# A change to a kernel

A Trainium2 kernel in raw Bass. Each change is traced through the code before it is run; then its result is given, and at the end why.

## The inputs

From the reference program:

~~~python
D_MODEL = 1024
BATCH = 1
SEQ = 256
DEPTH = 2
DEC_BATCH = 8
DEC_SEQ = 1
PAST_LEN = 2048
PAGE_SIZE = 128
N_HEADS = 4
HEAD_DIM = 64
GROUP_W = N_HEADS * HEAD_DIM
A_Q_LORA = 256
A_KV_LORA = 128
A_NOPE = 64
A_ROPE = 32
A_V = HEAD_DIM
ROPE_THETA = 10000.0
B_PATTERNS = ((128, 1), (512, 4), (2048, 16))
B_WIN_MAX = 2048
C_DK = HEAD_DIM
C_DV = HEAD_DIM
D_DK = 128
D_DV = HEAD_DIM
CHUNK = 64
Q_BLOCK = 128
D_FF = 2816
EPS = 1e-6
NEG_BIG = -1e30
MLA_SCALE = 1.0 / math.sqrt(A_NOPE + A_ROPE)
B_SCALE = 1.0 / math.sqrt(HEAD_DIM)
IN_WIDTHS = (A_Q_LORA, A_KV_LORA, A_ROPE,
             GROUP_W, GROUP_W, GROUP_W,
             N_HEADS * C_DK, N_HEADS * C_DK, N_HEADS * C_DV, N_HEADS, N_HEADS, N_HEADS * C_DV,
             N_HEADS * D_DK, N_HEADS * D_DK, N_HEADS * D_DV, N_HEADS * D_DV)
N_IN = sum(IN_WIDTHS)
kernel_name = 'hybrid_mla_dilated_mlstm_hgrn2_step'
~~~

The reference program's inputs, by name, type and shape:

~~~text
x_prompt: float32 [1, 256, 1024]
x_sample: float32 [8, 1, 1024]
cache_mla_latent: float32 [2, 160, 128, 128]
cache_mla_krope: float32 [2, 160, 128, 32]
cache_swa_k: float32 [2, 8, 2048, 4, 64]
cache_swa_v: float32 [2, 8, 2048, 4, 64]
state_mlstm_C: float32 [2, 8, 4, 64, 64]
state_mlstm_n: float32 [2, 8, 4, 64]
state_mlstm_m: float32 [2, 8, 4]
state_hgrn_S: float32 [2, 8, 4, 128, 64]
page_table: int32 [8, 16]
g_ffn1: float32 [2, 1024]
w1_gate: float32 [2, 1024, 2816]
w1_up: float32 [2, 1024, 2816]
w1_down: float32 [2, 2816, 1024]
g_mix: float32 [2, 1024]
w_in: float32 [2, 1024, 3752]
a_gq: float32 [2, 256]
a_wuq: float32 [2, 256, 384]
a_gqn: float32 [2, 64]
a_gqr: float32 [2, 32]
a_gkv: float32 [2, 128]
a_gkr: float32 [2, 32]
a_wukv: float32 [2, 128, 512]
a_gkn: float32 [2, 64]
b_gq: float32 [2, 64]
b_gk: float32 [2, 64]
c_bi: float32 [2, 4]
c_bf: float32 [2, 4]
c_gout: float32 [2, 256]
d_lb_logits: float32 [2, 512]
d_gout: float32 [2, 256]
w_out: float32 [2, 1024, 1024]
g_ffn2: float32 [2, 1024]
w2_gate: float32 [2, 1024, 2816]
w2_up: float32 [2, 1024, 2816]
w2_down: float32 [2, 2816, 1024]
~~~

## The kernel

This version passes the check below. Parts that the changes do not touch are left out, as marked.

~~~python
import concourse.bass as bass
from concourse import mybir
from contextlib import ExitStack
D_MODEL, SEQ, DEPTH, DEC, PAST, PAGE = 1024, 256, 2, 8, 2048, 128
H, HD, GW = 4, 64, 256
QL, KVL, NOPE, ROPE, DK = 256, 128, 64, 32, 128
D_FF, EPS = 2816, 1e-6
PATTERNS = ((128, 1), (512, 4), (2048, 16))
P = 128
NT = SEQ + DEC
KC = D_MODEL // P
FT = D_FF // P
BLK = 3
ROWS = (P, P, DEC)
QKW = NOPE + ROPE
PAGES = PAST // PAGE
NPAT = len(PATTERNS)
W_B, W_C, W_I, W_O = QL + KVL + ROPE, QL + KVL + ROPE + 3 * GW, QL + KVL + ROPE + 6 * GW, QL + KVL + ROPE + 6 * GW + 2 * H
W_DQ = W_O + GW
W_DF, W_DI, W_DG = W_DQ + H * DK, W_DQ + 2 * H * DK, W_DQ + 2 * H * DK + GW
N_IN = W_DG + GW
CQ, CKV, CKR, BQ, BK, BV = 0, QL, QL + KVL, W_B, W_B + GW, W_B + 2 * GW
MQ, MK, MV = W_C, W_C + GW, W_C + 2 * GW
DI, GATE = MV + GW, MV + 2 * GW
TMW = GATE + 2 * GW
SLABS = [(0, W_B, CQ), (BQ, 2 * GW, BQ), (BV, GW, BV), (MQ, 2 * GW, MQ), (MV, GW + 2 * H, MV),
         (W_O, GW, GATE), (W_DQ, H * DK, None), (W_DF, H * DK, None), (W_DI, GW, DI), (W_DG, GW, GATE + GW)]
OUT_SLABS = [(0, 3), (3, 3), (6, 2)]
NG = FT // 2
ND = KC
FFN_SLABS = NG + ND
MIX_SLABS = len(SLABS) + len(OUT_SLABS)
RING = 3
LAYER_SLABS = 2 * FFN_SLABS + MIX_SLABS
assert LAYER_SLABS % RING == 0
SLOT = 2 * KC * 2 * P
G_Q, G_KV, G_KR, G_BQ, G_BK = 0, QL, QL + KVL, QL + KVL + ROPE, QL + KVL + ROPE + HD
G_QN = G_BK + HD
G_QR, G_KN = G_QN + NOPE, G_QN + NOPE + ROPE
G_OUT = G_KN + NOPE
G_N = G_OUT + 2 * GW
LEVELS = [128, 64, 32, 16, 8, 4, 2, 1]
K_ID = 0
K_AADD = P
K_BADD = K_AADD + 3 * P
K_BMUL = K_BADD + 3 * P
K_WM = K_BMUL + 3 * P
K_LV = K_WM + 3 * P
K_SELH = K_LV + (len(LEVELS) - 1) * P
K_SELJ = K_SELH + H * P
K_COS = K_SELJ + 32
K_SIN = K_COS + BLK * ROPE // 2
K_N = K_SIN + BLK * ROPE // 2
X_MQ, X_MK, X_MV, X_DI, X_CO, X_DG, X_QD, X_F, X_K, X_I, X_LF = 0, 64, 128, 192, 256, 320, 384, 512, 640, 768, 769
X_N = 770
A_SCALE, B_SCALE, M_SCALE, D_SCALE = (NOPE + ROPE) ** -0.5, HD ** -0.5, HD ** -0.5, DK ** -0.5
X_MIN = -43.0
RING_LAT = 2 * RING - 1
K_SLOTS = 2
KR_RING = range(3, 7)
RUNS = 8
N_STORE = 8
N_PSTATE = 4
N_SSTATE = 3 * 4 + 1
N_SCRATCH = 11
QUADS = 4
CREDIT = 2
OUT_CREDIT = 3
RMAX = bass.bass_isa.ReduceOp.max
def tickets():
    out = []
    for n, (_, _, col) in enumerate(SLABS):
        if col is None:
            out += [(n, "head", h) for h in range(H)]
        else:
            out += [(n, "rows", b) for b in range(BLK)]
        if n == 4:
            out += [(n, "gate", 0), (n, "gate", 1)]
    return out
TICKETS = tickets()
NTK = len(TICKETS)
def build(nc, t):
    f32 = mybir.dt.float32
    ACT, ALU, AX = mybir.ActivationFunctionType, mybir.AluOpType, mybir.AxisListType
    MUL, ADD, SUB, MAX, MIN = ALU.mult, ALU.add, ALU.subtract, ALU.max, ALU.min
    ctx = ExitStack()
    with ctx:
        def sb(name, shape, dt=f32):
            return ctx.enter_context(nc.sbuf_tensor(name, shape, dt))
        made = {}
        def sem(name):
            if name not in made:
                made[name] = ctx.enter_context(nc.semaphore(name))
            return made[name]
# ... lines 95 to 98 left out
        TM = sb("TM", [P, BLK, TMW])
# ... lines 100 to 138 left out
        sst = sb("sst", [P, 10])
        decs = sb("decs", [P, 9, (PAGES + 1) * H])
        SB = sb("SB", [P, DEC, NPAT, H])
        jq = sb("jq", [P, 2 * 16 + 3 * 32])
        nst = sb("nst", [P, 16])
        red = sb("red", [P, 2 * HD + 1])
        HS = sb("HS", [32, 2, HD])
        vT = sb("vT", [P, 2, DEC])
        bsum = sb("bsum", [P, DEC, 2, H])
        U = sb("U", [P, 8968])
        def cut(buf, at, *shape):
            n = 1
            for d in shape:
                n *= d
            v = buf[:, at:at + n]
            if len(shape) == 1:
                return v
            names = "abcd"[:len(shape)]
            return v.rearrange("p (" + " ".join(names) + ") -> p " + " ".join(names), **dict(zip(names[1:], shape[1:])))
# ... lines 158 to 160 left out
        QT = cut(U, 0, H, SEQ)
        KT = cut(U, 1024, H, SEQ)
        pairT = cut(U, 2048, 4, 2, SEQ)
        S = cut(U, 4096, H, 3 * P)
        PT = cut(U, 5632, H, 3 * P)
        WT = cut(U, 7168, H, 3 * P)
        CGS = cut(U, 8704, H, HD + 1)
# ... lines 168 to 180 left out
        ATD = cut(U, 0, H, 3, P)
        HCD = cut(U, 2048, 2, 2 * H, HD)
        QP = [cut(U, 3072, H, SEQ), cut(hf, 0, H, SEQ)]
        KP = [cut(U, 4096, H, SEQ), cut(U, 5120, H, SEQ)]
        KE = cut(U, 5120, 2, H, DK)
        TMPD = cut(U, 6144, H, 2, P)
        DGS = cut(U, 6144, H, HD)
        E2 = cut(U, 7168, H, SEQ)
        SM = cut(U, 7168, 3, H, DK)
        sqo = cut(U, 3072, 2, 2 * H, HD)
        QD = cut(actf, 0, H, NT)
        FD = cut(actf, H * NT, H, NT)
        KD = cut(actf, 2 * H * NT, H, NT)
# ... lines 194 to 198 left out
        CG = cut(hf, 0, KC, NT)
        latU = cut(U, 0, DEC - RING_LAT, PAGES, KVL)
        def lat(b):
            if b >= RING_LAT:
                return latU[:, b - RING_LAT]
            return cut(ring[:, (FFN_SLABS + len(SLABS) + b // 2) % RING, :], (b % 2) * PAGES * KVL, PAGES, KVL)
        latT = cut(TM[:, 0, :], 0, PAGES, P)
        SQ = cut(TM[:, 1, :], 0, 4, GW)
        krT = cut(TM[:, 1, :], 4 * GW, 4 * P)
        part = cut(TM[:, 1, :], 4 * GW + 4 * P, KVL)
        rsk = decs[:, 0, :]
        num, ssq, SA, PA = (decs[:, 1 + 2 * i:3 + 2 * i, :] for i in range(4))
        VB = cut(U, 0, DEC, NPAT, GW)
        Qbc = cut(U, 6144, DEC, GW)
        SI = cut(U, 8192, X_N)
        KB = cut(hf, 0, K_SLOTS, NPAT, GW)
# ... lines 215 to 219 left out
        STC = cut(actf, 0, 16, HD)
        STD = cut(actf, 1024, 32, HD)
        OUTER = cut(actf, 3072, 32, HD)
        banks = ctx.enter_context(nc.psum_tensor("bank", [P, 8 * 512], f32))
        ps = [banks[:, 512 * i:512 * (i + 1)] for i in range(8)]
        page_pairs = [banks[:, 512 * i:512 * (i + 2)].rearrange("p (k n) -> p k n", k=2) for i in (4, 6)]
        def bank(i, rows, *shape):
            return cut(ps[i], 0, *shape)[0:rows]
# ... lines 228 to 232 left out
        def kr(b):
            w = PAGES * ROPE
            if b in KR_RING:
                return cut(ring[:, (FFN_SLABS + len(SLABS) + RING - 1) % RING, :], PAGES * KVL + (b - KR_RING[0]) * w, w)
            return {0: cut(actf, FT * NT - w, w), 1: rp[:, :, :].rearrange("p a n -> p (a n)")[:, 0:w],
                    2: sg[:, :, :].rearrange("p a n -> p (a n)")[:, 0:w], DEC - 1: cut(U, 6144, w)}[b]
        def rep(ap, at, n):
            shape = list(ap.shape)
            return ap.unsqueeze(at).broadcast_to(shape[:at] + [n] + shape[at:])
# ... lines 242 to 245 left out
        def slab_arrived(eng, l, n, more=0):
            eng.wait_ge(loaded[n % RING], (l * (LAYER_SLABS // RING) + more + (n // RING + 1)) * 32)
        def settled(eng):
            eng.sem_inc(sem("settled"), 1)
        block = ctx.enter_context(nc.Block())
        @block.sync
        def _(sp):
# ... lines 253 to 255 left out
            for j in range(RUNS):
                sp.dma_start(pidx[j * PAGES:(j + 1) * PAGES, DEPTH, :], t["page_table"].rearrange("o (b g) -> g (o b)", b=DEC),
                             allow_slow_non_contiguous=True).then_inc(sem("constants_loaded"), 16)
            for dst, name in ((cst, "constants"), (gcols, "g_col"), (lbx, "lb_col"), (cbias, "c_bias")):
# ... lines 260 to 263 left out
                def gate_up(j, n):
                    dst = ring[:, n % RING, :].rearrange("p (g c n) -> p g c n", g=2, c=KC)
                    sp.dma_start(dst[:, 0], gate[:, :, bass.ds(j * (2 * P), 2 * P)]).then_inc(loaded[n % RING], 16)
                    sp.dma_start(dst[:, 1], up[:, :, bass.ds(j * (2 * P), 2 * P)]).then_inc(loaded[n % RING], 16)
                def down_tile(m, n):
                    dst = ring[:, n % RING, 0:FT * P].rearrange("p (c n) -> p c n", c=FT)
                    for k in range(0, FT, FT // 2):
                        sp.dma_start(dst[:, k:k + FT // 2], down[:, k:k + FT // 2, bass.ds(m * P, P)])\
                            .then_inc(loaded[n % RING], 16)
# ... lines 273 to 296 left out
                def halves(src, c, w, n):
                    dst = ring[:, n % RING, 0:KC * w].rearrange("p (c n) -> p c n", c=KC)
                    for k in range(0, KC, KC // 2):
                        sp.dma_start(dst[:, k:k + KC // 2], src[:, k:k + KC // 2, c:c + w]).then_inc(loaded[n % RING], 16)
# ... lines 301 to 336 left out
            def gather_latents(b):
                pool.indirect_dma_start(lat(b).rearrange("p g c -> p (g c)"), None, lat_runs,
                                        bass.IndirectOffsetOnAxis(ap=pidx[:, DEPTH, b:b + 1], axis=0)).then_inc(pages_loaded[b], 16)
            def gather_rotary(b):
                pool.indirect_dma_start(kr(b), None, kr_runs,
                                        bass.IndirectOffsetOnAxis(ap=pidx[:, DEPTH, b:b + 1], axis=0)).then_inc(pages_loaded[b], 16)
            def shift(l, f):
                n = (PAST - 1) * GW
                for b in range(DEC // 2):
                    pool.wait_ge(sem("ffn_tiles"), l * (2 * FT) + (f * FT + 5 * b + 1 + CREDIT))
                    for x in ("k", "v"):
                        src = t[f"cache_swa_{x}"][bass.ds(l, 1)].rearrange("a b t w -> (a b) (t w)")
                        dst = t[f"s_swa_{x}"][bass.ds(l, 1)].rearrange("a b t w -> (a b) (t w)")
                        i = f * (DEC // 2) + b
                        pool.dma_start(dst[i:i + 1, 0:n].rearrange("a (q n) -> (a q) n", q=64),
                                       src[i:i + 1, GW:GW + n].rearrange("a (q n) -> (a q) n", q=64))\
                            .then_inc(sem("window_shifted"), 16)
            qd, fd, kd = (jq[:, 32 + 32 * g:64 + 32 * g] for g in range(3))
            q, k = jq[:, 0:16], jq[:, 16:32]
            def state_d_decay(l):
                pool.drain()
                pool.wait_ge(sem("state_m"), l + 1)
                pool.tensor_tensor(OUTER, rep(kd, 2, HD), rep(SI[:, X_DI:X_DI + HD], 1, 32), MUL)
                pool.tensor_tensor(STD, STD, rep(fd, 2, HD), MUL)
            def state_d_products(l):
                pool.drain()
                pool.tensor_tensor(STD, STD, OUTER, ADD)
                pool.drain()
                pool.tensor_tensor(OUTER, STD, rep(qd, 2, HD), MUL).then_inc(sem("state_d_products"), 1)
            def state_c_decay(l):
                pool.drain()
                pool.wait_ge(sem("state_exp"), l + 1)
                settled(pool)
                pool.tensor_scalar(k, k, sst[:, 8:9], M_SCALE, MUL, MUL)
                pool.tensor_scalar(cut(actf, 0, 1024), cut(actf, 0, 1024), sst[:, 7:8], None, MUL)
                pool.tensor_scalar(nst[:, :], nst[:, :], sst[:, 7:8], None, MUL)
            def state_c_products(l):
                pool.drain()
                pool.wait_ge(sem("state_d_summed"), l + 1)
                settled(pool)
                O16 = OUTER[:, 0:16, :]
                pool.tensor_tensor(O16, rep(k, 2, HD), rep(SI[:, X_MV:X_MV + HD], 1, 16), MUL)
                pool.tensor_tensor(nst[:, :], nst[:, :], k, ADD)
                pool.drain()
                pool.tensor_tensor(STC, STC, O16, ADD)
                pool.tensor_tensor(k, nst[:, :], q, MUL)
                pool.drain()
                pool.tensor_tensor(O16, STC, rep(q, 2, HD), MUL).then_inc(sem("states_updated"), 1)
# ... lines 385 to 416 left out
                def level_decays(i):
                    half = LEVELS[i]
                    n = SEQ // (2 * half)
                    mid = max(half - 1, 0)
                    for h in range(H):
                        fv, dv = (v.rearrange("p (n s) -> p n s", n=n) for v in (FD[:, h, 0:SEQ], D1v[:, h, :]))
                        last = pool.tensor_tensor(dv, fv, rep(fv[:, :, mid], 2, 2 * half), SUB)
                    last.then_inc(sem("level_diff"), 1)
# ... lines 425 to 517 left out
        def _(act):
# ... lines 519 to 525 left out
            def inverse_roots(dst, src, widths):
                for a, b, w in widths:
                    act.activation(dst[:, a:b], src[:, a:b], ACT.Ln, bias=eps[0:dst.shape[0], :], scale=1.0 / w)
                act.drain()
                lo, hi = widths[0][0], widths[-1][1]
                return act.activation(dst[:, lo:hi], dst[:, lo:hi], ACT.Exp, scale=-0.5)
            def norm(l, k):
                act.wait_ge(sem("mean_square"), l * 3 + (k + 1))
                inverse_roots(rstd, bank(6, P, NT), [(0, NT, D_MODEL)]).then_inc(sem("rstd_ready"), 1)
            def sigmoid(dst, src):
                act.activation(dst, src, ACT.Exp, scale=-1.0)
                act.drain()
                act.activation(dst, dst, ACT.Ln, bias=1.0)
                act.drain()
                return act.activation(dst, dst, ACT.Exp, scale=-1.0)
            def ffn(l, f):
                with act.Fori(0, FT // 2) as j:
                    for q in range(2):
                        act.wait_ge(sem("gate_up_out"), l * (2 * FT) + j * 2 + (f * FT + q + 1))
                        act.activation(sg[:, q, :], bank(2 * q, P, NT), ACT.Exp, scale=-1.0).then_inc(sem("gate_exp"), 1)
# ... lines 546 to 564 left out
            def softmax_exp(l, a):
                act.wait_ge(sem("scores_shifted"), l * 2 + (a + 1))
                act.activation(S[:, :, :], S[:, :, :], ACT.Exp).then_inc(sem("scores_exp"), 1)
                for h in range(H):
                    act.wait_ge(sem("probs_turned"), (l * 2 + a) * H + (h + 1))
                    act.copy(PT[:, h, :], bank(4 + h, P, 3 * P)).then_inc(sem("probs_copied"), 1)
            with act.Fori(0, DEPTH) as l:
# ... lines 572 to 650 left out
                act.activation(CG[0:H, 2, :], CG[0:H, 2, :], ACT.Ln, bias=1.0).then_inc(sem("mgate_log"), 1)
                act.wait_ge(sem("mweights"), l + 1)
                act.activation(WT[:, :, :], WT[:, :, :], ACT.Exp, scale=-1.0)
                act.activation(wd[:, :, :], wd[:, :, :], ACT.Exp, scale=-1.0)
                act.activation(emt[:, :, :], gT[:, 2:4, :], ACT.Exp, scale=-1.0).then_inc(sem("mweights_exp"), 1)
                for i, half in enumerate(LEVELS):
                    if i:
                        act.wait_ge(sem("level_ready"), l * len(LEVELS) + i)
                    act.wait_ge(sem("level_diff"), l * len(LEVELS) + (i + 1))
                    if half > 1:
                        dv, ev = (v.rearrange("p h (n r s) -> p (h n) r s", r=2, s=half) for v in (D1v, E1v))
                        act.activation(ev[:, :, 0, :], dv[:, :, 0, :], ACT.Exp, scale=-1.0)
                        act.activation(ev[:, :, 1, :], dv[:, :, 1, :], ACT.Exp).then_inc(sem("level_exp"), 1)
                    else:
                        act.activation(E1v, D1v, ACT.Exp)
                        act.activation(E2[:, :, :], D1v, ACT.Exp, scale=-1.0).then_inc(sem("level_exp"), 1)
                act.wait_ge(sem("levels_done"), l + 1)
                for h in range(H):
                    last = act.activation(E1v[:, h, :], FD[:, h, 0:SEQ], ACT.Exp, scale=-1.0, bias=FD[:, h, SEQ - 1:SEQ])
                last.then_inc(sem("end_exp"), 1)
                act.wait_ge(sem("end_turned"), l + 1)
                for i in range(2):
                    act.copy(KE[:, i], bank(6 + i, P, H, DK))
                for i in range(3):
                    last = act.copy(SM[0:DEC, i], bank(i, DEC, H, DK))
                last.then_inc(sem("end_copied"), 1)
                act.wait_ge(sem("row_squares"), l * 4 + 3)
                inverse_roots(rs, st, [(0, 16, HD)]).then_inc(sem("row_roots"), 1)
                for i in range(4):
                    act.wait_ge(sem("mixed_out"), l * 4 + (i + 1))
                    act.copy(o_T[:, 4 + i, 0:SEQ], bank(4 + i, P, SEQ)).then_inc(sem("mixed_turned"), 1)
                act.wait_ge(sem("rows_stored"), (l + 1) * 16 * N_STORE)
                def copy_pages(b, c):
                    act.wait_ge(sem("lat_turned"), (l * DEC + b) * 4 + (c + 1))
                    act.copy(latT[:, 4 * c:4 * c + 4, :], bank(c % 2, P, 4, P)).then_inc(sem("lat_copied"), 1)
                def roots(b):
                    act.wait_ge(sem("page_taken"), (l * DEC + b + 1) * PAGES)
                    inverse_roots(rsk, ssq[:, b % 2, :], [(0, PAGES * H, NOPE)]).then_inc(sem("page_roots"), 1)
                def exps(b):
                    act.wait_ge(sem("latent_shifted"), l * DEC + (b + 1))
                    act.activation(PA[:, b % 2, :], SA[:, b % 2, :], ACT.Exp, scale=A_SCALE).then_inc(sem("latent_exp"), 1)
                    if b == 3:
                        act.wait_ge(sem("state_m"), l + 1)
                        act.activation(sst[:, 7:10], sst[:, 4:7], ACT.Exp).then_inc(sem("state_exp"), 1)
                copy_pages(0, 0)
                for b in range(DEC):
                    for c in range(4):
                        if c < 3:
                            copy_pages(b, c + 1)
                        elif b + 1 < DEC:
                            copy_pages(b + 1, 0)
                        if c == 2:
                            act.wait_ge(sem("kr_turned"), l * DEC + (b + 1))
                            act.copy(krT, bank(2, P, 4 * P)).then_inc(sem("kr_copied"), 1)
                        for g in range(4 * c, 4 * c + 4, 2):
                            n = (l * DEC + b) * PAGES + g
                            act.wait_ge(sem("page_out"), n + 2)
                            act.activation(SQ[:, g % 4:g % 4 + 2, :], page_pairs[g // 2 % 2][:, :, 0:GW], ACT.Square)\
                                .then_inc(sem("page_squared"), 2)
                        if b and c == 0:
                            roots(b - 1)
                        if b > 1 and c == 1:
                            exps(b - 2)
                roots(DEC - 1)
                exps(DEC - 2)
                exps(DEC - 1)
                act.wait_ge(sem("oA_out"), l + 1)
                for i in range(2):
                    last = act.copy(o_T[:, i, :], bank(4 + i, P, NT))
                last.then_inc(sem("oA_copied"), 1)
                for i in range(4):
                    act.wait_ge(sem("q_spread"), l * 4 + (i + 1))
                    last = act.copy(Qbc[:, 2 * i:2 * i + 2, :], bank(i, P, 2, GW))
                last.then_inc(sem("q_spread_copied"), 1)
                act.wait_ge(sem("vnew_turned"), l + 1)
                act.copy(wmx[:, 1, :], bank(6, P, DEC * H))
                act.copy(vT[:, :, :], bank(7, P, 2, DEC)).then_inc(sem("vnew_copied"), 1)
                act.wait_ge(sem("row_squares"), l * 4 + 4)
                inverse_roots(rs[0:32], st[0:32], [(0, 2, HD)]).then_inc(sem("row_roots"), 1)
                act.wait_ge(sem("states_turned"), l + 1)
                for g in range(2):
                    for h in range(H):
                        src = cut(ps[4 + g], 0, DEC, H)[0:HD, :, h]
                        last = act.copy(o_T[HD * (h % 2):HD * (h % 2) + HD, 4 + 2 * g + h // 2, SEQ:NT], src)
                last.then_inc(sem("states_copied"), 1)
                act.wait_ge(sem("window_shifted_max"), l + 1)
                act.activation(SB[:, :, :, :], SB[:, :, :, :], ACT.Exp, scale=B_SCALE)
                act.activation(wmx[:, 3, :], wmx[:, 3, :], ACT.Exp, scale=B_SCALE).then_inc(sem("window_exp"), 1)
                norm(l, 2)
                ffn(l, 1)
            for b in range(BLK):
                for g in range(2):
                    i = 2 * b + g
                    act.wait_ge(sem("y_out"), i + 1)
                    act.copy(xin[0:ROWS[b], b, g * 512:g * 512 + 512], bank(i, ROWS[b], 512)).then_inc(sem("y_turned"), 1)
        @block.vector
        def _(dve):
# ... lines 748 to 759 left out
            last.then_inc(sem("page_runs_ready"), 1)
            dve.tensor_reduce(lbt[:, 0, :], lbx[:, :, :].rearrange("p l h -> p h l"), AX.X, MAX)
            dve.drain()
            dve.tensor_tensor(lbs[:, :, H:2 * H], lbx[:, :, :], rep(lbt[:, 0, :], 1, DEPTH), SUB).then_inc(sem("lb_shifted"), 1)
            dve.wait_ge(sem("lb_exp"), 1)
            dve.tensor_reduce(lbt[:, 0, :], lbs[:, :, 0:H].rearrange("p l h -> p h l"), AX.X, ADD)
            dve.drain()
            dve.reciprocal(lbt[:, 1, :], lbt[:, 0, :])
# ... lines 768 to 784 left out
            def norm(l, k):
                dve.wait_ge(sem("rstd_ready"), l * 3 + (k + 1))
                for c in range(KC):
                    dve.scalar_tensor_tensor(h_T[:, c, :], x_T[:, c, :], gcol[:, k * KC + c:k * KC + c + 1], rstd[:, :],
                                             MUL, MUL).then_inc(sem("h_ready"), 1)
            def ffn(l, f):
                with dve.Fori(0, FT // 2) as j:
                    for q in range(2):
                        dve.wait_ge(sem("gate_exp"), l * (2 * FT) + j * 2 + (f * FT + q + 1))
                        dve.tensor_scalar(sg[:, q, :], sg[:, q, :], 1.0, None, ADD)
                        dve.drain()
                        dve.reciprocal(sg[:, q, :], sg[:, q, :])
                        dve.drain()
                        dve.tensor_tensor(sg[:, q, :], sg[:, q, :], bank(2 * q, P, NT), MUL)
                        dve.drain()
                        dve.tensor_tensor(act_T[:, bass.ds(j * 2 + q, 1), :].rearrange("p a t -> p (a t)"), sg[:, q, :],
                                          bank(2 * q + 1, P, NT), MUL).then_inc(sem("ffn_tiles"), 1)
            def stream(l, k, factor):
                for m in range(KC):
                    dve.wait_ge(sem("stream_out"), l * (3 * KC) + (k * KC + m + 1 + OUT_CREDIT))
                    dve.scalar_tensor_tensor(x_T[:, m, :], bank(4 + m % 2, P, NT), factor, x_T[:, m, :], MUL, ADD)\
                        .then_inc(sem("stream_added"), 1)
                    dve.drain()
                    dve.tensor_tensor(sqx[:, :] if m else ssum[:, :], x_T[:, m, :], x_T[:, m, :], MUL)
                    dve.drain()
                    if m:
                        last = dve.tensor_tensor(ssum[:, :], ssum[:, :], sqx[:, :], ADD)
                last.then_inc(sem("squares_ready"), 1)
            def gain(at, w, *reps):
                g = gains[:, at:at + w]
                for n in reversed(reps):
                    g = rep(g, 1, n)
                return g
            def rope(x, c, s, tmp):
                dve.tensor_tensor(tmp[0], x[0], c, MUL)
                dve.tensor_tensor(tmp[1], x[1], s, MUL)
                dve.tensor_tensor(tmp[2], x[0], s, MUL)
                dve.tensor_tensor(tmp[3], x[1], c, MUL)
                dve.drain()
                dve.tensor_tensor(x[0], tmp[0], tmp[1], SUB)
                return dve.tensor_tensor(x[1], tmp[2], tmp[3], ADD)
            def softmax(l, a, scale, mask, times):
# ... lines 827 to 832 left out
                for i in range(2):
                    dve.tensor_reduce(mxs[:, i, :], tiles[i], AX.X, MAX)
                dve.drain()
                for i in range(2):
# ... lines 837 to 842 left out
                for i in range(2):
                    dve.tensor_reduce(mxs[:, i, :], tiles[i], AX.X, ADD)
                dve.drain()
                dve.reciprocal(mxs[:, :, :], mxs[:, :, :])
# ... lines 847 to 850 left out
            def latent_rows(l):
# ... lines 852 to 854 left out
                dve.drain()
                dve.tensor_reduce(st[:, 0:3], sq1[:, :, CQ:CKV], AX.X, ADD)
                dve.tensor_reduce(st[:, 3:6], sq1[:, :, CKV:CKR], AX.X, ADD)
                dve.tensor_reduce(st[:, 6:9], sq1[:, :, CKR:BQ], AX.X, ADD)
                dve.tensor_reduce(st[:, 9:33].rearrange("p (b g) -> p b g", b=BLK),
                                  sq1[:, :, BQ:BV].rearrange("p b (g d) -> p b g d", d=HD), AX.X, ADD)\
                    .then_inc(sem("row_squares"), 1)
                dve.wait_ge(sem("row_roots"), l * 4 + 1)
# ... lines 863 to 876 left out
            def latent_qk(l):
# ... lines 878 to 881 left out
                for at, v in ((0, sq2[:, :, :, 0:NOPE]), (12, sq2[:, :, :, NOPE:]), (24, sq3)):
                    last = dve.tensor_reduce(st[:, at:at + 12].rearrange("p (b h) -> p b h", b=BLK), v, AX.X, ADD)
                last.then_inc(sem("row_squares"), 1)
                dve.wait_ge(sem("row_roots"), l * 4 + 2)
# ... lines 886 to 902 left out
                dve.drain()
                dve.tensor_reduce(nst1[:, 0, :], qk[s], AX.X, ADD)
                dve.drain()
                dve.tensor_tensor(nsm[:, 0], rep(nst1[:, 0, :], 1, DEC), rep(ident[s, 0:DEC], 2, H), MUL)\
                    .then_inc(sem("qk_final"), 1)
            def output_gates(l):
                dve.wait_ge(sem("w_in_copied"), (l + 1) * NTK)
                dve.tensor_scalar(E1g, TM[:, :, GATE:TMW], X_MIN, None, MAX).then_inc(sem("gates_bounded"), 1)
                dve.wait_ge(sem("gates_sigmoid"), l + 1)
                dve.tensor_copy(TM[:, :, GATE:GATE + GW], E1g[:, :, 0:GW])
                dve.tensor_tensor(TM[:, :, GATE + GW:], TM[:, :, GATE + GW:], E1g[:, :, GW:], MUL)
                dve.drain()
                dve.tensor_tensor(TM[:, :, GATE:], TM[:, :, GATE:], gain(G_OUT, 2 * GW, BLK), MUL)
            def mlstm(l):
                dve.wait_ge(sem("w_in_out"), (l + 1) * NTK)
                r = slice(0, H)
                T = slice(0, SEQ)
# ... lines 920 to 1010 left out
            def hgrn(l):
# ... lines 1012 to 1028 left out
                dve.drain()
                dve.tensor_reduce(st[:, 0:16].rearrange("p (b h) -> p b h", b=2), sqo, AX.X, ADD).then_inc(sem("row_squares"), 1)
                dve.wait_ge(sem("row_roots"), l * 4 + 3)
                dve.tensor_tensor(HCD, HCD, rep(rs[:, 0:16].rearrange("p (b h) -> p b h", b=2), 3, HD), MUL)
# ... lines 1033 to 1035 left out
            def context(l, b):
                dve.wait_ge(sem("ctx_out"), l * DEC + (b + 1))
                t0, t1 = (cut(dtmp[:, i, :], 0, H) for i in range(2))
                new = PA[:, b % 2, PAGES * H:]
                dve.tensor_tensor(t0, ps[3][:, 132:136], new, ADD)
                dve.tensor_scalar(t1, new, latn[:, SEQ + b:SEQ + b + 1], None, MUL)
                dve.drain()
                dve.reciprocal(t0, t0)
                dve.tensor_tensor(t1, t1, ps[3][:, 128:132], ADD)
                dve.drain()
                dve.tensor_tensor(ctxT[:, :, SEQ + b], t1, t0, MUL).then_inc(sem("ctx_done"), 1)
            def take_values(l, b):
                dve.wait_ge(sem("values_out"), l * DEC + (b + 1))
                dve.tensor_copy(part, ps[3][:, 0:KVL]).then_inc(sem("values_taken"), 1)
            def latent_scores(l, b):
                K = PAGES * H
                dve.wait_ge(sem("page_roots"), l * DEC + (b + 1))
                dve.tensor_tensor(SA[:, b % 2, 0:K], num[:, b % 2, 0:K], rsk[:, 0:K], MUL)
                dve.drain()
                dve.wait_ge(sem("kr_scores"), l * DEC + (b + 1))
                dve.tensor_tensor(SA[:, b % 2, 0:K], SA[:, b % 2, 0:K], ps[2][:, 0:K], ADD).then_inc(sem("kr_taken"), 1)
                dve.drain()
                dve.tensor_reduce(lmx[:, 0, :], SA[:, b % 2, 0:K].rearrange("p (g h) -> p h g", h=H), AX.X, MAX)\
                    .then_inc(sem("latent_max"), 1)
            def latent_shift(l, b):
                K = PAGES * H
                dve.wait_ge(sem("latent_max_all"), l * DEC + (b + 1))
                new = nsA[:, b * H:b * H + H]
                dve.tensor_tensor(lmx[:, 2, :], lmx[:, 1, :], new, MAX)
                dve.drain()
                dve.tensor_tensor(SA[:, b % 2, K:], new, lmx[:, 2, :], SUB)
                sv = SA[:, b % 2, 0:K].rearrange("p (g h) -> p g h", h=H)
                dve.tensor_tensor(sv, sv, rep(lmx[:, 2, :], 1, PAGES), SUB).then_inc(sem("latent_shifted"), 1)
            def latent_sum(l, b):
                dve.wait_ge(sem("latent_exp"), l * DEC + (b + 1))
                dve.tensor_reduce(lsum[:, :], PA[:, b % 2, 0:PAGES * H].rearrange("p (g h) -> p h g", h=H), AX.X, ADD)\
                    .then_inc(sem("latent_summed"), 1)
            def latent_samples(l):
                dve.memset(ps[3][:, 0:KVL], 0.0).then_inc(sem("values_cleared"), 1)
                for b in range(DEC):
                    for g in range(0, PAGES, 2):
                        n = (l * DEC + b) * PAGES + g
                        c = GW + b * H
                        dve.wait_ge(sem("page_squared"), n + 2)
                        dve.tensor_reduce(ssq[:, b % 2, g * H:g * H + 2 * H], SQ[:, g % 4:g % 4 + 2, :].rearrange(
                            "p k (h d) -> p (k h) d", h=H), AX.X, ADD)
                        dve.tensor_copy(num[:, b % 2, g * H:g * H + 2 * H].rearrange("p (k h) -> p k h", k=2),
                                        page_pairs[g // 2 % 2][:, :, c:c + H]).then_inc(sem("page_taken"), 2)
                        if g == 2:
                            if b > 1:
                                latent_shift(l, b - 2)
                            if b:
                                latent_scores(l, b - 1)
                        if g == 4 and b > 2:
                            context(l, b - 3)
                        if g == 6 and b > 1:
                            latent_sum(l, b - 2)
                        if g == 12 and b > 1:
                            take_values(l, b - 2)
                    if b == 2:
                        dve.wait_ge(sem("state_loaded"), (l + 1) * 16 * 20)
                        for j in range(4):
                            r = slice(32 * j, 32 * j + 32)
                            dve.tensor_copy(jq[r, 0:32].rearrange("p (g k) -> p g k", g=2),
                                             SI[r, 0:2 * HD].rearrange("p (g k) -> p g k", g=2)[:, :, 16 * j:16 * j + 16])
                            dve.tensor_copy(jq[r, 32:128].rearrange("p (g k) -> p g k", g=3),
                                             SI[r, X_QD:X_I].rearrange("p (g k) -> p g k", g=3)[:, :, 32 * j:32 * j + 32])
                        dve.tensor_tensor(sst[:, 2:3], sst[:, 0:1], SI[:, X_LF:X_LF + 1], ADD)
                        dve.drain()
                        dve.tensor_tensor(sst[:, 3:4], sst[:, 2:3], SI[:, X_I:X_I + 1], MAX)
                        dve.drain()
                        dve.tensor_tensor(sst[:, 4:5], sst[:, 2:3], sst[:, 3:4], SUB)
                        dve.tensor_tensor(sst[:, 5:6], SI[:, X_I:X_I + 1], sst[:, 3:4], SUB)
                        dve.tensor_scalar(sst[:, 6:7], sst[:, 3:4], -1.0, None, MUL).then_inc(sem("state_m"), 1)
                    if b == 5:
                        dve.wait_ge(sem("state_d_products"), l + 1)
                        dve.tensor_reduce(red[:, HD + 1:], OUTER.rearrange("p k v -> p v k"), AX.X, ADD)\
                            .then_inc(sem("state_d_summed"), 1)
                    if b == 7:
                        dve.wait_ge(sem("states_updated"), l + 1)
                        dve.tensor_reduce(red[:, 0:HD], OUTER[:, 0:16, :].rearrange("p k v -> p v k"), AX.X, ADD)
                        dve.tensor_reduce(red[:, HD:HD + 1], jq[:, 16:32], AX.X, ADD).then_inc(sem("states_summed"), 1)
                latent_shift(l, DEC - 2)
                latent_scores(l, DEC - 1)
                context(l, DEC - 3)
                latent_sum(l, DEC - 2)
                take_values(l, DEC - 2)
                context(l, DEC - 2)
                latent_shift(l, DEC - 1)
                latent_sum(l, DEC - 1)
                take_values(l, DEC - 1)
                context(l, DEC - 1)
            def spread(l):
                s = slice(0, DEC)
                dve.tensor_tensor(qm[s], rep(TM[s, 2, BQ:BQ + GW], 1, DEC), rep(ident[s, 0:DEC], 2, GW), MUL)
                dve.tensor_tensor(prod[s, 0, :], TM[s, 2, BQ:BQ + GW], TM[s, 2, BK:BK + GW], MUL)
                dve.drain()
                dve.tensor_reduce(nst1[:, 1, :], prod[s, 0, :].rearrange("p (h d) -> p h d", h=H), AX.X, ADD)
                dve.drain()
                dve.tensor_tensor(nsm[:, 1], rep(nst1[:, 1, :], 1, DEC), rep(ident[s, 0:DEC], 2, H), MUL)\
                    .then_inc(sem("q_masked"), 1)
            def states(l):
# ... lines 1138 to 1151 left out
                dve.drain()
                dve.tensor_reduce(st[r, 0:2], red[r, 0:2 * HD].rearrange("p (g d) -> p g d", g=2), AX.X, ADD)\
                    .then_inc(sem("row_squares"), 1)
                dve.wait_ge(sem("row_roots"), l * 4 + 4)
# ... lines 1156 to 1159 left out
            def windows(l):
                dve.wait_ge(sem("q_spread_copied"), l + 1)
                settled(dve)
                for b in range(DEC):
# ... lines 1164 to 1167 left out
                    dve.drain()
                    dve.tensor_reduce(SB[:, b], prod.rearrange("p i (h d) -> p i h d", h=H), AX.X, ADD)
                dve.drain()
                dve.wait_ge(sem("vnew_copied"), l + 1)
                dve.memset(ps[7], 0.0).then_inc(sem("window_cleared"), 1)
                def w(i):
                    return wmx[:, i, :].rearrange("p (b h) -> p b h", h=H)
                over_keys = SB[:, :, :, :].rearrange("p b i h -> p b h i")
                dve.tensor_reduce(w(0), over_keys, AX.X, MAX).then_inc(sem("window_max"), 1)
                dve.wait_ge(sem("window_max_all"), l + 1)
                dve.tensor_tensor(wmx[:, 2, :], wmx[:, 2, :], wmx[:, 1, :], MAX)
# ... lines 1179 to 1182 left out
                dve.tensor_scalar(wmx[:, 3, :], wmx[:, 3, :], float(NPAT), None, MUL)
                dve.tensor_reduce(w(4), over_keys, AX.X, ADD).then_inc(sem("window_summed"), 1)
                dve.wait_ge(sem("window_sum_out"), l + 1)
                dve.tensor_tensor(wmx[:, 5, :], ps[6][:, 0:DEC * H], wmx[:, 3, :], ADD)
# ... lines 1187 to 1233 left out
        def _(pe):
            def turn(out, src, rows):
                return pe.transpose(out, src, ident[0:rows, 0:rows])
# ... lines 1237 to 1243 left out
            def norm(l, k):
                pe.wait_ge(sem("squares_ready"), l * 3 + (k + 1))
                pe.matmul(bank(6, P, NT), ones[:, 0:P], ssum[:, :], start=True, stop=True).then_inc(sem("mean_square"), 1)
# ... lines 1247 to 1249 left out
                def gate_up(j, n, more):
                    slab_arrived(pe, l, n, more)
                    w = ring[:, n % RING, :].rearrange("p (g c n) -> p g c n", g=2, c=KC)
                    for q in range(2):
                        pe.wait_ge(sem("ffn_tiles"), l * (2 * FT) + j * 2 + (f * FT + q + 1))
                        for g in range(2):
                            for c in range(KC):
                                last = pe.matmul(bank(2 * q + g, P, NT), w[:, g, c, q * P:(q + 1) * P], h_T[:, c, :],
                                                 start=(c == 0), stop=(c == KC - 1))
                        last.then_inc(sem("gate_up_out"), 1)
# ... lines 1260 to 1274 left out
            def project(l, first, last_slab):
                for n in range(first, last_slab):
                    slab_arrived(pe, l, FFN_SLABS + n)
                    w = SLABS[n][1]
                    W = ring[:, (FFN_SLABS + n) % RING, 0:KC * w].rearrange("p (c n) -> p c n", c=KC)
# ... lines 1280 to 1302 left out
            def latent_up(l):
                pe.wait_ge(sem("rows_final"), l + 1)
                for b in range(BLK):
                    for i, c in enumerate((CQ, CQ + P, CKV)):
                        last = turn(bank(4 + i, P, NT)[:, b * P:b * P + ROWS[b]], TM[0:ROWS[b], b, c:c + P], ROWS[b])
                last.then_inc(sem("down_turned"), 1)
# ... lines 1309 to 1339 left out
            def turn_pairs(l):
                pe.wait_ge(sem("u_copied"), l + 1)
                for i, c in enumerate((BQ, BK, MQ, MK)):
                    for g in range(2):
                        for b in range(2):
                            last = turn(bank(4 + i, P, 2, SEQ)[:, g, b * P:(b + 1) * P], TM[:, b, c + g * P:c + (g + 1) * P], P)
                last.then_inc(sem("pairs_turned"), 1)
# ... lines 1347 to 1421 left out
                def v(b, h):
                    return TM[:, b, DI + h * HD:DI + (h + 1) * HD]
# ... lines 1424 to 1448 left out
            def values(l, b):
                pe.wait_ge(sem("latent_summed"), l * DEC + (b + 1))
                if b:
                    pe.wait_ge(sem("values_taken"), l * DEC + b)
                else:
                    pe.wait_ge(sem("values_cleared"), l + 1)
                for g in range(PAGES):
                    r = 32 * (g % QUADS)
                    last = pe.matmul(ps[3][r:r + H, 0:KVL], PA[:, b % 2, g * H:(g + 1) * H], lat(b)[:, g, :],
                                     start=(g < QUADS), stop=(g >= PAGES - QUADS))
                last.then_inc(sem("values_out"), 1)
            def value_sum(l, b):
                if b:
                    pe.wait_ge(sem("ctx_done"), l * DEC + b)
                pe.wait_ge(sem("values_taken"), l * DEC + (b + 1))
                pe.matmul(ps[3][:, 128:132], part, cst[:, K_SELJ:K_SELJ + H], start=True, stop=True)
                pe.matmul(ps[3][:, 132:136], ones[:, 0:P], lsum[:, :], start=True, stop=True).then_inc(sem("ctx_out"), 1)
            def latent_samples(l):
                pe.wait_ge(sem("mixed_turned"), (l + 1) * 4)
                def turn_pages(b, c):
                    if c == 0:
                        pe.wait_ge(pages_loaded[b], (l + 1) * 32)
                    if b:
                        pe.wait_ge(sem("lat_copied"), (l * DEC + b) * 4 + (c - 1))
                    elif c >= 2:
                        pe.wait_ge(sem("lat_copied"), l * (DEC * 4) + (c - 1))
                    for g in range(4):
                        last = turn(bank(c % 2, P, 4, P)[:, g, :], lat(b)[:, 4 * c + g, :], P)
                    last.then_inc(sem("lat_turned"), 1)
                def rotary_scores(b):
                    pe.wait_ge(sem("kr_copied"), l * DEC + (b + 1))
                    for j in range(4):
                        last = pe.matmul(cut(ps[2], 16 * j, 4, H), krT[:, j * P:(j + 1) * P], qrb[:, b], start=True, stop=True)
                    last.then_inc(sem("kr_scores"), 1)
                turn_pages(0, 0)
                for b in range(DEC):
                    for c in range(4):
                        if c < 3:
                            turn_pages(b, c + 1)
                        elif b + 1 < DEC:
                            turn_pages(b + 1, 0)
                        if c == 2:
                            if b:
                                pe.wait_ge(sem("kr_taken"), l * DEC + b)
                            for j in range(4):
                                last = turn(bank(2, P, 4, P)[:, j, :], kr(b)[:, j * P:(j + 1) * P], P)
                            last.then_inc(sem("kr_turned"), 1)
                        if c == 3 and b > 1:
                            values(l, b - 2)
                        if c == 0 and b > 2:
                            value_sum(l, b - 3)
                        pe.wait_ge(sem("lat_copied"), (l * DEC + b) * 4 + (c + 1))
                        for g in range(4 * c, 4 * c + 4):
                            n = (l * DEC + b) * PAGES + g
                            if g % 2 == 0 and (b or g >= 4):
                                pe.wait_ge(sem("page_taken"), n - 2)
                            pe.matmul(bank(4 + g % 4, P, GW + DEC * H), latT[:, g, :], wuk[:, :], start=True, stop=True)\
                                .then_inc(sem("page_out"), 1)
                        if c == 3:
                            rotary_scores(b)
                value_sum(l, DEC - 3)
                for b in (DEC - 2, DEC - 1):
                    values(l, b)
                    value_sum(l, b)
                pe.wait_ge(sem("ctx_done"), (l + 1) * DEC)
                for h in range(H):
                    last = pe.matmul(bank(4 + h // 2, P, NT)[HD * (h % 2):HD * (h % 2) + HD, :], wukv[:, h, NOPE:], ctxT[:, h, :],
                                     start=True, stop=True)
                last.then_inc(sem("oA_out"), 1)
            def samples(l):
                s = slice(0, DEC)
                pe.wait_ge(sem("q_masked"), l + 1)
                for i in range(4):
                    pe.matmul(bank(i, P, 2, GW), ones[s, 0:P], qm[s, 2 * i:2 * i + 2, :], start=True, stop=True)\
                        .then_inc(sem("q_spread"), 1)
                pe.matmul(bank(6, P, DEC, H), ones[s, 0:P], nsm[:, 1], start=True, stop=True)
                for g in range(2):
                    last = turn(bank(7, P, 2, DEC)[:, g, :], TM[s, 2, BV + g * P:BV + (g + 1) * P], DEC)
                last.then_inc(sem("vnew_turned"), 1)
                pe.wait_ge(sem("oA_copied"), l + 1)
                pe.wait_ge(sem("states_summed"), l + 1)
                pe.matmul(bank(5, 32, 2 * HD + 1), cst[:, K_SELJ:K_SELJ + 32], red[:, :], start=True, stop=True)\
                    .then_inc(sem("red_out"), 1)
                pe.wait_ge(sem("heads_ready"), l + 1)
                settled(pe)
                for g in range(2):
                    last = turn(bank(4 + g, HD, 32), HS[:, g, :], 32)
                last.then_inc(sem("states_turned"), 1)
                pe.wait_ge(sem("window_summed"), l + 1)
                pe.matmul(bank(6, P, DEC * H), ones[:, 0:P], wmx[:, 4, :], start=True, stop=True).then_inc(sem("window_sum_out"), 1)
                pe.wait_ge(sem("window_v_loaded"), (l + 1) * DEC * NPAT * 16)
                pe.wait_ge(sem("window_probs"), l + 1)
                pe.wait_ge(sem("window_cleared"), l + 1)
# ... lines 1542 to 1596 left out
def program(nc, tensors):
    build(nc, tensors)
# ... lines 1599 to 1606 left out
    def put(at, m):
        for i, (a, b) in enumerate(tiles):
            out[:, at + i * P:at + (i + 1) * P] = m[a * P:(a + 1) * P, b * P:(b + 1) * P]
# ... lines 1610 to 1630 left out
def kernel(**x):
# ... lines 1632 to 1640 left out
    for k in ("cache_swa_k", "cache_swa_v"):
        ins[k] = a[k].reshape(DEPTH, DEC, PAST, GW)
    ins["page_table"] = a["page_table"].reshape(1, DEC * PAGES)
    ins["gains"] = np.concatenate([a[k] for k in ("a_gq", "a_gkv", "a_gkr", "b_gq", "b_gk", "a_gqn", "a_gqr", "a_gkn",
                                                  "c_gout", "d_gout")], axis=1)
# ... lines 1646 to 1651 left out
    t = {k: nc.dram_tensor("in_" + k, v.shape, mybir.dt.from_np(v.dtype), kind="ExternalInput").ap() for k, v in ins.items()}
# ... lines 1653 to 1658 left out
    for k, shape in outs.items():
        t[k] = nc.dram_tensor("out_" + k, shape, f32, kind="ExternalOutput").ap()
    t["scratch"] = nc.dram_tensor("scratch", (DEPTH, DEC, H, X_N), f32, kind="Internal").ap()
# ... lines 1662 to 1675 left out
~~~

## The check

Each version is built for the chip and then run in the instruction-level simulator with its race detector on. The run must end, and the outputs must be finite and agree with the reference within bounds. A version can fail by a data race, a semaphore race, a deadlock, NaN or inf, wrong values, a read of memory that it has not written, or a refusal by the build. The simulator fills memory that was never written with NaN and refuses most reads of bytes that still belong to an earlier tile. The race detector takes semaphore waits and drains, with what follows from them, as order. Queue order serves between TensorE's matmuls and transposes, except in the row-tile case below; on another engine it does not order a compute instruction's write after an earlier compute instruction's read, whatever the distance. It also counts as data races, when nothing orders them, two engines on one PSUM bank and 32-partition quadrant, reads included; two matmuls from different row tiles of one tiling mode into one bank and quadrant; and two Pool instructions in which different Q7 cores both read or both write the same 16 partitions, the cores being counted from each operand's start partition. A wait on an engine's compute instruction covers its earlier compute instructions. Most reads of SBUF or PSUM bytes last written under another tensor's name are refused, padding included.

## Change 1, to the kernel above

~~~diff
--- before.py
+++ after.py
@@ -684,7 +684,7 @@
                     act.wait_ge(sem("lat_turned"), (l * DEC + b) * 4 + (c + 1))
                     act.copy(latT[:, 4 * c:4 * c + 4, :], bank(c % 2, P, 4, P)).then_inc(sem("lat_copied"), 1)
                 def roots(b):
-                    act.wait_ge(sem("page_taken"), (l * DEC + b + 1) * PAGES)
+                    act.wait_ge(sem("page_summed"), (l * DEC + b + 1) * PAGES)
                     inverse_roots(rsk, ssq[:, b % 2, :], [(0, PAGES * H, NOPE)]).then_inc(sem("page_roots"), 1)
                 def exps(b):
                     act.wait_ge(sem("latent_shifted"), l * DEC + (b + 1))
@@ -705,6 +705,8 @@
                         for g in range(4 * c, 4 * c + 4, 2):
                             n = (l * DEC + b) * PAGES + g
                             act.wait_ge(sem("page_out"), n + 2)
+                            if b or g >= 4:
+                                act.wait_ge(sem("page_summed"), n - 2)
                             act.activation(SQ[:, g % 4:g % 4 + 2, :], page_pairs[g // 2 % 2][:, :, 0:GW], ACT.Square)\
                                 .then_inc(sem("page_squared"), 2)
                         if b and c == 0:
@@ -1070,17 +1072,21 @@
                 dve.wait_ge(sem("latent_exp"), l * DEC + (b + 1))
                 dve.tensor_reduce(lsum[:, :], PA[:, b % 2, 0:PAGES * H].rearrange("p (g h) -> p h g", h=H), AX.X, ADD)\
                     .then_inc(sem("latent_summed"), 1)
+            def page_sums(l, b, g):
+                dve.wait_ge(sem("page_squared"), (l * DEC + b) * PAGES + g + 2)
+                dve.tensor_reduce(ssq[:, b % 2, g * H:g * H + 2 * H], SQ[:, g % 4:g % 4 + 2, :].rearrange(
+                    "p k (h d) -> p (k h) d", h=H), AX.X, ADD).then_inc(sem("page_summed"), 2)
             def latent_samples(l):
                 dve.memset(ps[3][:, 0:KVL], 0.0).then_inc(sem("values_cleared"), 1)
                 for b in range(DEC):
                     for g in range(0, PAGES, 2):
                         n = (l * DEC + b) * PAGES + g
                         c = GW + b * H
-                        dve.wait_ge(sem("page_squared"), n + 2)
-                        dve.tensor_reduce(ssq[:, b % 2, g * H:g * H + 2 * H], SQ[:, g % 4:g % 4 + 2, :].rearrange(
-                            "p k (h d) -> p (k h) d", h=H), AX.X, ADD)
+                        dve.wait_ge(sem("page_out"), n + 2)
                         dve.tensor_copy(num[:, b % 2, g * H:g * H + 2 * H].rearrange("p (k h) -> p k h", k=2),
                                         page_pairs[g // 2 % 2][:, :, c:c + H]).then_inc(sem("page_taken"), 2)
+                        if g:
+                            page_sums(l, b, g - 2)
                         if g == 2:
                             if b > 1:
                                 latent_shift(l, b - 2)
@@ -1092,6 +1098,7 @@
                             latent_sum(l, b - 2)
                         if g == 12 and b > 1:
                             take_values(l, b - 2)
+                    page_sums(l, b, PAGES - 2)
                     if b == 2:
                         dve.wait_ge(sem("state_loaded"), (l + 1) * 16 * 20)
                         for j in range(4):
@@ -1502,6 +1509,7 @@
                             n = (l * DEC + b) * PAGES + g
                             if g % 2 == 0 and (b or g >= 4):
                                 pe.wait_ge(sem("page_taken"), n - 2)
+                                pe.wait_ge(sem("page_squared"), n - 2)
                             pe.matmul(bank(4 + g % 4, P, GW + DEC * H), latT[:, g, :], wuk[:, :], start=True, stop=True)\
                                 .then_inc(sem("page_out"), 1)
                         if c == 3:
~~~

### Trace

1. The hunks in diff order.
- ACT `roots(b)`: the wait moves from `page_taken` to the new semaphore `page_summed`, same target `(l*DEC+b+1)*PAGES`.
- ACT page loop: for `b or g >= 4`, a new wait `page_summed >= n - 2` before the Square into `SQ`.
- DVE: new helper `page_sums(l, b, g)`. It waits on `page_squared`, reduces two `SQ` slots into `ssq`, and increments `page_summed` by 2.
- DVE page loop: the wait becomes `page_out >= n + 2`. The `num` copy from `page_pairs` (banks 4/5 or 6/7) comes first, then `page_sums(l, b, g - 2)` if g is nonzero.
- DVE after the page loop: `page_sums(l, b, PAGES - 2)`.
- PE page loop: an extra wait `page_squared >= n - 2` on even g beside `page_taken`.

2. Counts of `page_summed`. `page_sums(g')` takes the count within a sample from g' to g' + 2. Sixteen pages give 8 calls: seven in the loop (g = 2..14 sum g' = 0..12) and one for g' = 14 after it. That is 16 per sample, and the next sample starts at 16(b+1). `roots(b)` waits for 16(b+1) in layer 0, reached by `page_sums(b, 14)`. Only DVE increments it, in order, and nothing clears it in the printed lines. `sem("page_summed")` creates the name on first use. The total number of semaphores cannot be formed from the printed lines; one is added.

3. `SQ` slots. Can the Square for g overwrite slots not yet summed? It writes slots g%4 and g%4+1, last held by g-4. At b=0, g=4, ACT waits `page_summed >= 2`, which is `page_sums(0)`. At b=3, g=0, n=48, the target is 46, reached by `page_sums(2, 12)`, the former owner of slots 0 and 1. At b=7, g=14, n=126, the target is 124, reached by `page_sums(7, 10)`. The new `if b or g >= 4` wait closes this. The reader's side is `page_squared >= n' + 2`, so each sum sees its Square.

4. PE reuse of the banks. Page g=4 at b=0 writes bank 4, last read for page 0. It waits `page_taken >= 2` (DVE copy of 0 and 1) and `page_squared >= 2` (Square of 0 and 1). Page 5 writes bank 5 under the same waits, which covered both pages of the pair. At b=1, g=0, n=16, both targets are 14, the pair 12/13, which is what banks 4 and 5 hold. With both readers now separate, PE waits on both. The PE write against either reader closes.

5. Do the two readers of one pair still have an order between them? In the old loop DVE waited on `page_squared >= n + 2` before its copy, so the ACT read of the pair was complete. Now, for b=0, g=0:
- ACT: `wait_ge(page_out, 2)`, no `page_summed` wait as b=0 and g<4, then Square reads `page_pairs[0][:, :, 0:256]`, banks 4 and 5.
- DVE: `wait_ge(page_out, 2)`, then `tensor_copy` reads `page_pairs[0][:, :, 256:260]`, banks 4 and 5.
Both cover 128 partitions, hence all four quadrants of both banks. The columns are disjoint, but the Trainium skill's PSUM page states that a ScalarE read with a VectorE read on one bank and quadrant collides even at disjoint columns.

6. Could another wait order them? ACT before DVE: the last DVE wait on ACT before copy(0) in a layer concerns earlier work, never Square(0). `page_out` comes from PE, whose wait before page 0 covers no Square of that page. DVE before ACT: Square(0) waits on nothing that follows copy(0); `page_taken` is waited on only by PE.

7. A middle trip, b=3, g=6, n=54. DVE issues copy(4), `page_sums(2)`, then at g=6 copy(6), `page_sums(4)`. ACT before Square(6) waits `page_summed >= 52`, which is `page_sums(2)`, ahead of copy(6) in the DVE queue. So copy(6) is not implied. DVE's most recent wait before copy(6) is `page_squared` for pair 2, so Square(6) is not implied either. Both start on `page_out >= 56`, on banks 6 and 7. The last trip, b=7, g=14, n=126: both wait for 128, and `page_summed >= 124` is `page_sums(10)`, again ahead of copy(14). The pair is unordered on every trip.

8. Does a wait cycle stop the kernel before this? At b=0: PE produces 0 to 3 freely apart from `lat_copied`; ACT squares 0 and 2; DVE copies 0, copies 2, sums 0; PE then proceeds to 4. At b=1, DVE at g=2 copies 2, sums 0 and calls `latent_scores(0)`, needing `page_roots` from `roots(0)`. ACT reaches it after Square(0) and Square(2); the latter needs `page_summed >= 16`, already given by `page_sums(0, 14)` at the end of sample 0. At b=2, `latent_sum` at g=6 needs `exps(0)`, after Square(6), which needs `page_sums(2)` from the g=4 trip. `take_values` at g=12 needs `values(0)`, which PE issues before page 12. No cycle appears.

9. `num` and `ssq` halves. copy(b, 0) overwrites `num[b%2]`, read by `latent_scores(b-2)`. PE waited `kr_taken` for sample b-2 before its c==2 turns in sample b-1, and `page_out` for sample b follows; the increment on `kr_taken` covers the earlier read of `num`. For `ssq[b%2]`, `page_sums(b, 0)` waits on Square(b, 0), which ACT issues after `roots(b-2)`, and a wait on an engine's compute instruction covers its earlier compute instructions. `rsk`, rewritten by `roots(b-1)`, is guarded since `page_summed >= 16b` comes after `latent_scores(b-2)` in DVE. All three close.

10. Operands of the moved instructions are the old ones, legal as before: one PSUM input for the copy, SBUF for the reduce. The values written do not change.

11. Weighing. The counts, the `SQ` ring, PE reuse and liveness hold. The one fault is certain on every schedule that the detector judges by order: ACT's Square and DVE's `num` copy read the same banks and quadrants with only `page_out` before both. It is met at the first page pair of layer 0. The forecast is a PSUM bank conflict, reported as a data race.

Verdict before the run: it fails with a data race (chance of passing: 3 in 100).

### Result

The version failed with a data race.

~~~text
PsumBankConflict: PSUM bank conflict (core 0): DVE READ(bank) and the earlier Activation READ(bank) both use PSUM bank 4, partitions 0-31, and nothing orders them: the earlier instruction is Activation instruction #191 and engine DVE is only synchronized with Activation instructions through #189.
Prior Instruction I-2980 : ACT Activation out=[dt.float32@TM_set+2720:[[8160, 128], [1, 512]]] in=[dt.float32@bank_set+2048:[[4096, 128], [512, 2], [1, 256]], 0, 1, 0] func=ActivationFunctionType.Square  update:S[page_squared]+=2
Current Instruction I-5473 : DVE TensorCopy out=[dt.float32@decs_set+68:[[612, 128], [1, 8]]] in=[dt.float32@bank_set+2304:[[4096, 128], [512, 2], [1, 4]]]  update:S[page_taken]+=2
~~~

## Trying a fix

Step 5 found this fault: ACT's `Square` (I-2980, #191) and DVE's `num` copy (I-5473, known only through #189) read bank 4 unordered. The copy must wait for `page_squared`; its `page_out` wait is the faulty line. Waiting there, in the shared loop, covers every pair.

~~~diff
--- before.py
+++ after.py
@@ -1083,5 +1083,5 @@
                         n = (l * DEC + b) * PAGES + g
                         c = GW + b * H
-                        dve.wait_ge(sem("page_out"), n + 2)
+                        dve.wait_ge(sem("page_squared"), n + 2)
                         dve.tensor_copy(num[:, b % 2, g * H:g * H + 2 * H].rearrange("p (k h) -> p k h", k=2),
                                         page_pairs[g // 2 % 2][:, :, c:c + H]).then_inc(sem("page_taken"), 2)
~~~

Each copy again follows its pair's `Square`, so the two reads of a bank are ordered, while the reduce stays behind the copy. The new cycle to fear is `Square(g)` waiting on `page_sums(g - 4)`, but that runs in trip g - 2, before the copy that waits for `Square(g)`. Across samples, the last sum runs before the second pair's `Square` needs it. Counts stay unchanged. The main residual risk is a fault in left-out lines. Chance of passing: 93 in 100.

The patched version passed the check.

The pass confirms that ordering the copy after `Square` clears the fault with the delayed sums in place; it was not run on a chip. The patch cures the fault. It gives up the change's start of the copy at `page_out`, and keeps the sum behind the copy. PE's added `page_squared` wait is now implied by `page_taken`, and no run tested it alone. The printed page loop shows no second place to mend.

## Why change 1 failed

The deciding rule is the check's: two engines on one PSUM bank and quadrant conflict when nothing orders them, even when both read. The PSUM page of the Trainium skill has the same rule. Before the change, DVE's `page_squared` wait protected the pair.

A chip would be harmed when the reads overlap: that page measured such reads at disjoint columns raising `PSUM_COLLISION`, and colliding readers mostly getting wrong data.

The trace in hindsight. Step 5 decided it, naming the exact pair, b=0 and g=0 on bank 4, and step 6 excluded other orders; the result confirms both.

Step 7 is wrong in one detail: "DVE's most recent wait before copy(6) is `page_squared` for pair 2". At b=3 the g=4 trip then calls `context(l, 0)`, which waits on `ctx_out`, and the g=6 trip waits `page_out >= 56`. Neither follows from Square(6), so the conclusion stands.

The failing run stopped at the first pair and left steps 3, 4, 8 and 9 open beyond it. The patched version ran to the end with the same `SQ` slots, `page_summed` counts and delayed sums, which supports those steps. It has the copy wait for `Square`, so it does not prove them for the change as first written.

To carry over. When a change makes a second engine wait on the PE producer instead of on the first PSUM reader, check whether ScalarE and VectorE can then read one bank and quadrant together, even in disjoint columns.
